# A change to a kernel

A Trainium2 kernel in raw Bass. Each change is traced through the code before it is run; then its result is given, and at the end why.

## The inputs

From the reference program:

~~~python
D_MODEL = 1024
BATCH = 1
SEQ = 1024
DEPTH = 2
DEC_BATCH = 8
DEC_SEQ = 8
PAST_LEN = 256
PAGE_SIZE = 128
N_A = DEPTH // 2
N_B = DEPTH - N_A
RET_HEADS = 8
RET_DK = D_MODEL // RET_HEADS
RET_DV = 2 * RET_DK
RET_QK_W = RET_HEADS * RET_DK
RET_V_W = RET_HEADS * RET_DV
RET_IN_W = 2 * RET_QK_W + 2 * RET_V_W
RET_CHUNK = 128
ROPE_BASE = 10000.0
SB_HEADS = 16
SB_DH = D_MODEL // SB_HEADS
SB_W = SB_HEADS * SB_DH
SB_IN_W = 2 * SB_W
SB_QBLOCK = 128
SB_BIAS_INIT = -6.0
EPS = 1e-6
kernel_name = "yoco_retention_stickbreaking_step"
F32 = jnp.float32
_drawn_inputs = setup_inputs
def setup_inputs(seed: int = 0) -> dict:
    key = jax.random.key(seed)
    ks = jax.random.split(key, 24)
    n_pages = PAST_LEN // PAGE_SIZE
    n_used = DEC_BATCH * n_pages
    n_pool = n_used + max(n_used // 4, 1)
    nrm = jax.random.normal
    page_table = jax.random.permutation(ks[0], n_pool)[:n_used].reshape(DEC_BATCH, n_pages).astype(jnp.int32)
    return {
        "x_prompt": nrm(ks[1], (BATCH, SEQ, D_MODEL), F32),
        "x_sample": nrm(ks[2], (DEC_BATCH, DEC_SEQ, D_MODEL), F32),
        "state_ret": 0.1 * nrm(ks[3], (N_A, DEC_BATCH, RET_HEADS, RET_DK, RET_DV), F32),
        "cache_k": nrm(ks[4], (n_pool, PAGE_SIZE, SB_HEADS, SB_DH), F32),
        "cache_v": nrm(ks[5], (n_pool, PAGE_SIZE, SB_HEADS, SB_DH), F32),
        "page_table": page_table,
        "c_prompt": nrm(ks[6], (BATCH, D_MODEL), F32),
        "c_sample": nrm(ks[7], (DEC_BATCH, D_MODEL), F32),
        "ada_w": nrm(ks[8], (DEPTH, D_MODEL, 3 * D_MODEL), F32) * D_MODEL ** -0.5,
        "ada_b": 0.01 * nrm(ks[9], (DEPTH, 3 * D_MODEL), F32),
        "norm_g": 1.0 + 0.05 * nrm(ks[10], (DEPTH, D_MODEL), F32),
        "ret_w_in": nrm(ks[11], (N_A, D_MODEL, RET_IN_W), F32) * D_MODEL ** -0.5,
        "ret_norm_g": 1.0 + 0.05 * nrm(ks[12], (N_A, RET_V_W), F32),
        "ret_w_out": nrm(ks[13], (N_A, RET_V_W, D_MODEL), F32) * RET_V_W ** -0.5,
        "kv_norm_g": 1.0 + 0.05 * nrm(ks[14], (D_MODEL,), F32),
        "w_kv": nrm(ks[15], (D_MODEL, 2 * SB_W), F32) * D_MODEL ** -0.5,
        "sb_q_g": 1.0 + 0.05 * nrm(ks[16], (N_B, SB_DH), F32),
        "sb_k_g": 1.0 + 0.05 * nrm(ks[17], (SB_DH,), F32),
        "sb_w_in": nrm(ks[18], (N_B, D_MODEL, SB_IN_W), F32) * D_MODEL ** -0.5,
        "sb_w_out": nrm(ks[19], (N_B, SB_W, D_MODEL), F32) * SB_W ** -0.5,
        "sb_bias": SB_BIAS_INIT + 0.5 * nrm(ks[20], (N_B, SB_HEADS), F32),
    }
def setup_inputs(seed=0):
    import zlib
    import numpy as np
    out = dict(_drawn_inputs(seed))
    spreads = {}
    factors = {'ret_norm_g': 2.675, 'sb_q_g': 42.999, 'sb_bias': 5.026}
    for name, (base, spread) in spreads.items():
        noise = np.random.default_rng([zlib.crc32(name.encode()), seed]).standard_normal(out[name].shape)
        drawn = base * np.exp(spread * noise) if base else spread * noise
        out[name] = __import__('jax').numpy.asarray(drawn.astype(out[name].dtype))
    for name, factor in factors.items():
        out[name] = (out[name] * factor).astype(out[name].dtype)
    return out
~~~

## The kernel

This version passes the check below. Parts that the changes do not touch are left out, as marked.

~~~python
import math
from contextlib import ExitStack
import concourse.bass as bass
from concourse import mybir
from concourse.alu_op_type import AluOpType as ALU
ACT = mybir.ActivationFunctionType
AX = mybir.AxisListType
F32 = mybir.dt.float32
F32R = mybir.dt.float32r
I32 = mybir.dt.int32
P = 128
D = 1024
KD = D // P
SEQ = 1024
NPT = SEQ // P
# ... lines 16 to 23 left out
DK, DV = 128, 256
AH = 16
# ... lines 26 to 57 left out
def build_program(nc, t_in, t_out):
    ctx = ExitStack()
    with ctx:
        persist = Persistent(nc, ctx, t_in)
        banks = ExitStack()
        at = nc.sbuf_base
        with ExitStack() as joined:
# ... lines 65 to 75 left out
            with ExitStack() as middle:
                pairs = PairBuffers(nc)
# ... lines 78 to 83 left out
                shared_kv_and_queries(nc, t_in, t_out, persist, x, rated, proj, pairs, kq_stored, handed, block, kq_sem)
# ... lines 85 to 87 left out
        attention(nc, t_in, t_out, persist, proj, first, sa, held, pairs, kq_stored, late, late_sem)
        output(nc, t_in, t_out, persist, first, sa, held)
class Persistent:
    def __init__(self, nc, ctx, t_in):
        def sb(name, shape, dt=F32):
            return ctx.enter_context(nc.sbuf_tensor(name, shape, dt))
# ... lines 94 to 96 left out
        gate_at = nc.sbuf_base
        self.gate = sb("gate", [NC, 2, D])
# ... lines 99 to 117 left out
        at = -(-nc.sbuf_base // 32) * 32
# ... lines 119 to 128 left out
        self.at = at = at_top(nc, 2 * KD * (QKV + DV) * 4)
# ... lines 130 to 141 left out
def opening(nc, t_in, ps, h, head):
    ctx = ExitStack()
    with ctx:
        def sb(name, shape, dt=F32):
            return ctx.enter_context(nc.sbuf_tensor(f"op_{name}", shape, dt))
# ... lines 147 to 156 left out
        bias = sb("bias", [P, NB])
# ... lines 158 to 193 left out
        def _(pool):
# ... lines 195 to 198 left out
            nc.gpsimd.memset(bias[:], 0.0).then_inc(bias_cleared, 1)
            pool.wait_ge(bias_cleared, 1)
            for c in range(CGS):
                pool.dma_start(bias[GW * c:GW * c + NC, :], t_in["ada_b"][0:1, c * NB:(c + 1) * NB].to_broadcast([NC, NB])).then_inc(bias_loaded, 16)
            for t in range(2, NT):
                load_tile(t)
            for l in range(2):
                pool.dma_start(ps.gate[:, l, :], t_in["ada_b"][l:l + 1, 2 * D:3 * D].to_broadcast([NC, D])).then_inc(bias_loaded, 16)
            pool.dma_start(ps.k_gain[:], t_in["sb_k_g"].rearrange("(o n) -> o n", o=1).to_broadcast([P, DH])).then_inc(bias_loaded, 16)
            pool.dma_start(ps.q_gain[:], t_in["sb_q_g"].to_broadcast([P, DH])).then_inc(bias_loaded, 16)
            pool.wait_ge(bias_loaded, 16 * (CGS + 4))
        @block.scalar
        def _(act):
            act.wait_ge(loaded, 96)
            nc.scalar.activation(cond_act[:], cond[:], ACT.Silu).then_inc(act_done, 1)
            for t in range(NT):
# ... lines 215 to 222 left out
                nc.scalar.activation(root[0:r, t:t + 1], ss[0:r, t:t + 1], ACT.Sqrt, scale=1.0 / D, bias=ps.eps[0:r]).then_inc(rooted, 1)
# ... lines 224 to 260 left out
        def _(dve):
# ... lines 262 to 269 left out
            def scale(t):
# ... lines 271 to 276 left out
                nc.vector.tensor_scalar(xn[0:r, t % 2, :], x_rows[0:r, t, :], rstd[0:r, t:t + 1], None, ALU.mult).then_inc(scaled, 1)
# ... lines 278 to 298 left out
            nc.vector.tensor_tensor(mod[:], acc[:, 0, :], bias[:], ALU.add).then_inc(added, 1)
# ... lines 300 to 310 left out
def tile_preparation(nc, ps, sem, sets, x, xn, full, squares, small, tr, proj, xn_free, h_free):
# ... lines 312 to 321 left out
    def act_slot(act, n, s):
# ... lines 323 to 331 left out
        if n == 0 and s in unrated:
# ... lines 333 to 337 left out
            nc.scalar.activation(root[0:r, s:s + 1], ss[0:r, s:s + 1], ACT.Sqrt, scale=1.0 / D,
                                 bias=ps.eps[0:r]).then_inc(rooted, 1)
# ... lines 340 to 355 left out
    def dve_slot(dve, n, s):
        t = s - 2
        if here(n, t):
# ... lines 359 to 367 left out
            else:
                each = [P, KD, DB, DS]
                cols = full[:, q % 2, :, 0:NS].rearrange("p k (b i) -> p k b i", b=DB)
                nc.vector.tensor_tensor(cols, tr(q)[:, :, 0:NS].rearrange("p k (b i) -> p k b i", b=DB),
                                        ps.gain[:, sets[n], :, 1:NC].unsqueeze(3).to_broadcast(each),
                                        ALU.mult).then_inc(sample_scaled, 1)
# ... lines 374 to 386 left out
def product(nc, dst, h_hi, h_lo, w_hi, w_lo, t, before=None):
# ... lines 388 to 422 left out
def retention_heads(nc, t_in, t_out, ps, h_in, w_of, first, ahead, block, sem):
    ctx = ExitStack()
    with ctx:
        def sb(name, shape, dt=F32):
            return ctx.enter_context(nc.sbuf_tensor(f"rt_{name}", shape, dt))
# ... lines 428 to 474 left out
        consts = sem("consts")
# ... lines 476 to 512 left out
        def _(sp):
            sp.dma_start(cos[:], t_in["rope_cos"]).then_inc(consts, 16)
            sp.dma_start(sin[:], t_in["rope_sin"]).then_inc(consts, 16)
            sp.dma_start(tables[:], t_in["decays"]).then_inc(consts, 16)
            sp.dma_start(causal[:], t_in["causal"]).then_inc(consts, 16)
            sp.dma_start(own_rows[:], t_in["own_rows"]).then_inc(consts, 16)
# ... lines 519 to 539 left out
            sp.dma_start(ps.gates[0], ps.gate[:, 0, :]).then_inc(gates_stored, 16)
# ... lines 541 to 578 left out
        def _(pe):
# ... lines 580 to 599 left out
            def attend(h, t):
                r = rows(t)
                pe.wait_ge(masked, after(h, t))
                pe.wait_ge(o_taken, freed(h, t, 1))
                if t == NPT:
                    pe.wait_ge(old_loaded, (h + 1) * 16)
                    pe.wait_ge(k_own_s, h + 1)
                    for i in range(2):
                        for c in range(4):
                            b, tokens = 4 * (c % 2) + 2 * (c // 2) + i, slice(32 * (c % 2), 32 * (c % 2) + 32)
                            nc.tensor.matmul(out[32 * c:32 * (c + 1), 0, 0:DV], q_diag[:, b, tokens], old[:, b, :], start=i == 0,
                                             stop=i == 1 and c >= 2, tile_position=(0, 32 * c))
                elif t > 0:
                    pe.wait_ge(state_ready, after(h, t - 1))
                    nc.tensor.matmul(out[0:r, 0, 0:DV], qk_t[:, t % R, 0, :], state[:], start=True, stop=False)
                last = nc.tensor.matmul(out[0:r, 0, 0:DV], probs[0:r, t % R, 0:r], v[0:r, t % R, :], start=t == 0, stop=True)
                if t < NPT:
                    pe.wait_ge(state_ready, freed(h, t, 1) if t else h * NT + CR)
                    last = nc.tensor.matmul(st[:, 0, 0:DV], rot[0:r, t % R, 1, :], v[0:r, t % R, :], start=True, stop=True)
                else:
                    pe.wait_ge(state_ready, after(h, NPT - 1))
                    pe.wait_ge(taken, after(h, NPT))
                    for i in range(2):
                        for g in range(4):
                            dst = (acc[:, 0], st[:, 0], acc[:, 1], tr[:, 0])[g]
                            part = slice(32 * g, 32 * (g + 1))
                            last = nc.tensor.matmul(dst[:, i * DV:(i + 1) * DV], k_own[part, i, :], v[part, t % R, :],
                                                    start=i == 0, stop=True, skip_group_check=True, tile_position=(32 * g, 0))
                last.then_inc(attended, 1)
# ... lines 629 to 728 left out
        def _(act):
# ... lines 730 to 776 left out
            def head(h, last, opens=False):
# ... lines 778 to 789 left out
                for t in range(NT):
                    if t < 3:
                        take_o(h, NT + t - 3)
                    if t == 3:
                        act.wait_ge(inverted, h + 1)
                        act.wait_ge(o_taken, after(h, NPT))
                        nc.scalar.activation(root[:], ss[:], ACT.Sqrt, scale=1.0 / DV, bias=ps.eps[:]).then_inc(rooted, 1)
# ... lines 797 to 822 left out
            def fill_x(part, k):
                cols = slice(part * 2 * P, (part + 1) * 2 * P)
                nc.scalar.activation(h_raw[:, k, cols], h_raw[:, k, cols], ACT.Identity, scale=ps.gain[:, 0, k, 0:1],
                                     bias=ps.shift[:, 0, k, 0:1]).then_inc(h_full, 1)
# ... lines 827 to 839 left out
            act.wait_ge(consts, 80)
# ... lines 841 to 846 left out
        def _(dve):
# ... lines 848 to 866 left out
            def modulate_samples():
                each = [P, KD, DB, DS]
                cols = h_raw_s[:].rearrange("p k (b i) -> p k b i", b=DB)
                nc.vector.tensor_tensor(cols, cols, ps.gain[:, 0, :, 1:NC].unsqueeze(3).to_broadcast(each), ALU.mult).then_inc(sample_scaled, 1)
                nc.vector.memset(ss[:], 1.0).then_inc(cleared, 1)
                dve.wait_ge(sample_scaled, 1)
                nc.vector.tensor_tensor(cols, cols, ps.shift[:, 0, :, 1:NC].unsqueeze(3).to_broadcast(each), ALU.add).then_inc(sample_full, 1)
# ... lines 874 to 880 left out
            def gate_part(h):
                dve.wait_ge(gate_made, h + 2)
                for c in range(4):
                    gate = ps.gate[:, 0, c * DV:(c + 1) * DV]
# ... lines 885 to 901 left out
            def mask(h, t):
# ... lines 903 to 905 left out
                nc.vector.tensor_tensor(probs[0:r, t % R, 0:r], sc[0:r, 0, 0:r], table, ALU.mult).then_inc(masked, 1)
# ... lines 907 to 918 left out
            def update(h, t):
                decay = tables[:, 0 if t < NPT else 1, 2, bass.ds(h, 1)]
                dve.wait_ge(attended, after(h, t))
                if t == 0:
                    dve.wait_ge(state_free, h + 1)
                    nc.vector.tensor_scalar(state[:], st[:, 0, 0:DV], decay, None, ALU.mult).then_inc(state_ready, 1)
                elif t < NPT:
# ... lines 926 to 928 left out
                    nc.vector.tensor_scalar(state[:], state_sum[:], decay, None, ALU.mult).then_inc(state_ready, 1)
                else:
# ... lines 931 to 938 left out
                    nc.vector.tensor_scalar(new[:], new[:], decay, None, ALU.mult).then_inc(new_ready, 1)
# ... lines 940 to 955 left out
            def rate(h, t):
                if t < NPT:
                    nc.vector.tensor_scalar(o[:, t, :], o[:, t, :], rstd[:, t:t + 1], None, ALU.mult).then_inc(rated, 1)
                    return
                dve.wait_ge(taken_g, h * GATES + 3)
                nc.vector.scalar_tensor_tensor(o[0:NS, t, :], o[0:NS, t, :], rstd[0:NS, t:t + 1], g_s, ALU.mult, ALU.mult).then_inc(rated, 1)
# ... lines 962 to 1046 left out
            dve.wait_ge(consts, 80)
# ... lines 1048 to 1055 left out
    def __init__(self, u, heads, c0, n, first, last, b=None):
        self.u, self.heads, self.c0, self.n, self.first, self.last, self.b = u, heads, c0, n, first, last, b
        self.scans = max(1, len(heads))
        self.wide = n * self.scans
        self.closes = heads[-1:] != (0,)
class SampleBuffers:
# ... lines 1062 to 1066 left out
    def __init__(self, nc, at):
        HP, NK, GR, GW, RING = self.HP, self.NK, self.GR, self.GW, self.RING
        def sb(name, shape, dt=F32):
            nonlocal at
            made = nc.alloc_sbuf_tensor_at(f"sa_{name}", shape, dt, offset=at)
            at += -(-4 * math.prod(shape[1:]) // 32) * 32
            return made
# ... lines 1074 to 1080 left out
        self.bias = sb("bias", [P, 2])
# ... lines 1082 to 1091 left out
        assert at <= nc.sbuf_top - KD * NB * 4
        self.k_pages = sb("k_pages", [P, RING, NPG, D])
        assert at <= nc.sbuf_top
# ... lines 1095 to 1097 left out
class PairBuffers:
    def __init__(self, nc):
        self.at = at = -(-nc.sbuf_base // 32) * 32
        def sb(name, shape, dt=F32):
            nonlocal at
            made = nc.alloc_sbuf_tensor_at(f"pa_{name}", shape, dt, offset=at)
            at += -(-4 * math.prod(shape[1:]) // 32) * 32
            return made
        self.parts = nc.alloc_sbuf_tensor_at("kq_parts_q", [P, 2, 2, NB // P, P], F32R, offset=at)
        self.k_t = sb("k_t0", [P, 2, SEQ], F32R)
        self.q_hi = sb("q_hi0", [P, 2, SEQ], F32R)
# ... lines 1109 to 1115 stand in the diff
        self.g_out = sb("g_out", [P, 2, NB])
        self.end = at
HEAD_LOADS = 12
# ... lines 1119 to 1128 left out
class Held:
    FIRST = NPT // 2
    LOADED = KD - 1
    def __init__(self, nc, sa, pairs, z):
        self.z = z
        self.at = pairs.at
        self.w_hi = nc.alloc_sbuf_tensor_at("ao_w_hi0", [P, KD, NB], F32R, offset=pairs.at)
        assert pairs.gates_at >= pairs.at + KD * NB * 4
        assert DB * sa.HP * sa.GW >= 2 * D
        self.gate_p = nc.alloc_sbuf_tensor_at("ao_gate_p", [P, D], F32, offset=sa.q_diag_at)
        self.gate_s = nc.alloc_sbuf_tensor_at("ao_gate_s", [NS, D], F32, offset=sa.q_diag_at + D * 4)
        self.scaled = nc.alloc_sbuf_tensor_at("ao_scaled", [P, 2, NB], F32, offset=pairs.gates_at)
        at = pairs.gates_at + SEQ * 4
        self.own_raw = nc.alloc_sbuf_tensor_at("ao_own_raw", [P, SEQ], F32, offset=at)
        self.own_lo = nc.alloc_sbuf_tensor_at("ao_own_lo", [P, SEQ], F32R, offset=at)
        self.a_hi = nc.alloc_sbuf_tensor_at("ao_a_hi", [P, NPT, KD, P], F32R, offset=pairs.queries_at)
        at = pairs.queries_at + KD * SEQ * 4
# ... lines 1146 to 1152 left out
def attention(nc, t_in, t_out, ps, proj, first, sa, held, pairs, kq_stored, ctx, sem):
    with ctx:
        def sb(name, shape, dt=F32):
            return ctx.enter_context(nc.sbuf_tensor(f"pa_{name}", shape, dt))
        PAIRS = AH // 2
        UNITS = PAIRS * NPT
# ... lines 1159 to 1161 left out
        pieces = []
        for u in range(UNITS):
            wide = (where(u)[1] + 1) * P
            spans = [(NB, wide - NB), (0, NB)] if wide > NB else [(0, wide)]
            for n, (c0, cols) in enumerate(spans):
                for heads in [(0, 1)] if cols <= NB // 2 else [(0,), (1,)]:
                    pieces.append(Piece(u, heads, c0, cols, n == 0, n == len(spans) - 1))
        HALF = len(pieces) // 2
        at = HALF + 13 - 9
        for b in range(DB):
            at += 9
            while not pieces[at - 1].closes:
                at += 1
            pieces.insert(at, Piece(None, (), 0, sa.NK, False, False, b))
        NPC = len(pieces)
        sample_at = [p for p in range(NPC) if pieces[p].b is not None]
        HP, NK, GR, GW, RING = sa.HP, sa.NK, sa.GR, sa.GW, sa.RING
        begins = [min(p for p in range(NPC) if pieces[p].u == u) for u in range(UNITS)]
        ends = [max(p for p in range(NPC) if pieces[p].u == u) for u in range(UNITS)]
        def sums_done(p):
            return len([n for n in range(p + 1) if pieces[n].closes])
        def read_by_sums(p):
            return sums_done(p if pieces[p].closes else p + 1)
        def scans_done(p):
            return sum(pieces[n].scans for n in range(p + 1))
        def in_small(p):
            pair, t = where(pieces[p].u)
            return t == pair % 2
        def key_column(p):
            end = 2 * P if in_small(p) else SEQ
            return end - (where(pieces[p].u)[1] + 1) * P + pieces[p].c0
        def keys_read(p):
            return [(in_small(p), hh, key_column(p) + 1, key_column(p) + pieces[p].n + 1) for hh in pieces[p].heads]
        def keys_written(p):
            return [(in_small(p), hh, key_column(p), key_column(p) + pieces[p].n) for hh in pieces[p].heads]
        def last_reader(p):
            if pieces[p].b is not None:
# ... lines 1199 to 1205 stand in the diff
        head_rows, bias = pairs.head_rows, pairs.bias
        w_t = sb("w_t", [P, WR, NB])
        v2 = sb("v2", [P, 2, NPT, 2 * DH])
        k_t = [pairs.k_t, sb("k_t1", [P, 2, SEQ], F32R)]
        q_hi = [pairs.q_hi, sb("q_hi1", [P, 2, SEQ], F32R)]
        q_lo = [pairs.q_lo, sb("q_lo1", [P, 2, SEQ], F32R)]
        take_after = sb("take", [P, TR - 4, NB])
        keep = sb("keep", [P, KR, NB])
        after_key = sb("after_key", [P, 2, SEQ + 8])
        after_small = sb("after_small", [P, 2, 2 * P + 8])
        assert nc.sbuf_base <= proj.kept
        def after(p):
            return after_small if in_small(p) else after_key
        def take(p):
            return ps.take[:, p % TR] if p % TR < 4 else take_after[:, p % TR - 4]
# ... lines 1221 to 1255 left out
        G_END = min(p for p in range(NPC) if steps_done_at(p) == [NT - 1])
        assert G_END + 4 < HALF
        taken_slots = set()
# ... lines 1259 to 1266 left out
        new_slots = {p: n for n, p in enumerate(free_slots(HALF - 6, 3))}
        page_slots = {}
        for b in range(DB):
            ready = max(sample_at[b - 2] + 2 if b >= 2 else 0, max(page_slots, default=max(new_slots) + 1) + 1)
# ... lines 1271 to 1279 stand in the diff
            turns += [("page", page_slots[p])] if p in page_slots else []
            turns += [("weights", p - LAG)] if p >= LAG else []
        turn_of = {what: n for n, what in enumerate(turns)}
# ... lines 1283 to 1296 left out
                engine.wait_ge(sa_ready, 1)
        def wait_taken(engine, p):
            if on_vector(p):
# ... lines 1300 to 1305 stand in the diff
            for n, count in enumerate(KQ_STORES):
                engine.wait_ge(kq_stored[n], 16 * count)
        v_rows = t_out["v_prompt"][0].rearrange("(t p) h d -> p t (h d)", p=P)
        @block.sync
        def _(sp):
            def load_pair(pair):
                if pair >= 2:
                    sp.wait_ge(scored, ends[NPT * (pair - 1) - 1] + 1)
                load_heads(sp, ps, pair, k_t[pair % 2], q_hi[pair % 2], q_lo[pair % 2], heads_loaded[pair % 2])
            def load_v(pair):
                if pair >= 2:
                    sp.wait_ge(attended, sums_done(ends[NPT * (pair - 1) - 1]))
                src = v_rows[:, :, pair * 2 * DH:(pair + 1) * 2 * DH]
                sp.dma_start(v2[:, pair % 2], src).then_inc(loaded["v"][pair % 2], 16)
            def load_g(pair):
                if pair >= 2:
                    sp.wait_ge(stored[pair % 2], 16 * (pair // 2))
                if pair == PAIRS // 2:
# ... lines 1324 to 1326 left out
            def load_samples():
                sp.dma_start(sa.pages[:], t_in["page_table"].rearrange("b (o n) -> o (b n)", o=1)).then_inc(pages_s, 16)
                for n, src in enumerate((ps.q_rows[SEQ:SEQ + NS, :], t_out["k_sample"].rearrange("b i h d -> (b i) (h d)"),
# ... lines 1330 to 1332 left out
                sp.dma_start(sa.bias_col[:], t_in["sb_bias"].rearrange("o (h u) -> (o h) u", u=1)).then_inc(inputs_s, 16)
# ... lines 1334 to 1344 left out
            def load_values(b):
                if b >= RING:
                    sp.wait_ge(attended, sums_done(sample_at[b - RING]))
                for n in range(NPG):
                    sa.load_page(sp, t_in, "cache_v", sa.v_pages[:, b % RING, n, :], b * NPG + n, v_page_s[b % RING])
            kq_landed(sp)
            load_v(0)
            load_g(0)
# ... lines 1353 to 1359 stand in the diff
                at = pieces[p]
                if p in turned_at and turned_at[p] + RING < DB:
                    load_keys(turned_at[p] + RING)
# ... lines 1363 to 1365 left out
                if at.b is None and p == begins[at.u] and at.u % NPT == 0 and 0 < at.u // NPT < PAIRS - 1:
                    load_pair(at.u // NPT + 1)
                if p in v_slots:
                    load_v(v_slots[p])
# ... lines 1370 to 1375 left out
                for b in range(RING, DB):
                    if p == sample_at[b - RING] + LAG + 3:
# ... lines 1378 to 1382 left out
            for n in range(2):
                sp.wait_ge(stored[n], 16 * len(range(n, PAIRS - 1, 2)))
# ... lines 1385 to 1390 left out
        def _(pool):
# ... lines 1392 to 1403 left out
            def weigh(p):
# ... lines 1405 to 1417 left out
                nc.gpsimd.tensor_tensor(own, own, later, ALU.mult).then_inc(weighed, 1)
# ... lines 1419 to 1429 left out
            for n in range(2):
                pool.wait_ge(stored[n], 16 * len(range(n, PAIRS - 1, 2)))
                pool.wait_ge(g_stored[n], 16 * len(range(n, NT, 2)))
        @block.tensor
        def _(pe):
# ... lines 1435 to 1455 left out
            def score(p):
# ... lines 1457 to 1474 left out
                for i, hh in enumerate(at.heads):
# ... lines 1476 to 1479 left out
            def turn_w(p):
                n = pieces[p].wide
                pe.wait_ge(weighed, p + 1)
                wait_turning(pe, "weights", p)
                dst = turning("weights", p)
                for b in range(n // P):
                    last = nc.tensor.transpose(dst[:, b * P:(b + 1) * P], take(p)[:, b * P:(b + 1) * P], ps.ident[:])
                if pieces[p].b is not None:
                    last = nc.tensor.transpose(dst[0:NS, NPG * P:(NPG + 1) * P], take(p)[:, PAST:NK], ps.ident[:])
                last.then_inc(w_turned, 1)
            def attend(p):
                at = pieces[p]
                wait_taken(pe, p)
# ... lines 1493 to 1500 stand in the diff
                if at.first and at.u % 4 == 0 and at.u >= NPT:
                    pe.wait_ge(out_taken, at.u // 4 - 1)
                if at.u % NPT == 0 and at.first:
                    pe.wait_ge(loaded["v"][pair % 2], 16 * (pair // 2 + 1))
                blocks = at.n // P
                for b in range(blocks):
                    for hh in range(2):
                        values = v2[:, pair % 2, at.c0 // P + b, hh * DH:(hh + 1) * DH]
                        if len(at.heads) == 2:
                            weights = w_t[:, p % WR, (hh * blocks + b) * P:(hh * blocks + b + 1) * P]
                        else:
                            weights = w_t[:, (p - 1 + hh) % WR, b * P:(b + 1) * P]
                        last = nc.tensor.matmul(out[hh * DH:(hh + 1) * DH, at.u // 4 % 2, t % 4 * P:(t % 4 + 1) * P], values,
                                                weights, start=at.first and b == 0, stop=at.last and b == blocks - 1,
                                                tile_position=(0, hh * DH))
                last.then_inc(attended, 1)
            def attend_sample(p, b):
# ... lines 1518 to 1523 left out
                for n in range(NPG + 1):
                    for j in range(GR):
                        cols = slice(W * j, W * (j + 1))
                        keys = w_t[:, p % WR, n * P + GW * j:n * P + GW * (j + 1)]
# ... lines 1528 to 1559 left out
            for p in range(NPC):
                if p + 1 < NPC:
                    score(p + 1)
                if p in new_slots:
                    turn_new(new_slots[p])
                if p in page_slots:
                    turn_pages(*page_slots[p])
# ... lines 1567 to 1583 stand in the diff
            pe.wait_ge(sticks, NPC)
            t = held.FIRST
            for k in range(KD):
# ... lines 1587 to 1597 left out
        def _(act):
            def stick(p):
                at = pieces[p]
                act.wait_ge(scored, p + 1)
                if p >= KR:
                    act.wait_ge(scanned, scans_done(p - KR))
                if p >= TR:
                    act.wait_ge(w_turned, p - TR + 1)
                signals = (remains, sticks)
                for part, dst in enumerate((keep[:, p % KR], take(p))):
                    for i in range(at.scans):
                        if at.b is not None:
                            shift = sa.bias[:, 1 - part:2 - part]
                        else:
                            head = 2 * where(at.u)[0] + at.heads[i]
                            shift = bias[:, 1 - part, head:head + 1]
# ... lines 1614 to 1616 left out
            def take_w(p):
                at = pieces[p]
                if on_vector(p):
                    return
                act.wait_ge(w_turned, p + 1)
                if p >= WR:
                    act.wait_ge(attended, read_by_sums(p - WR))
                n = at.wide if at.b is None else PAST
                last = nc.scalar.copy(w_t[:, p % WR, 0:n], turning("weights", p)[:, 0:n])
                if at.b is not None:
                    cols = slice(PAST, PAST + P)
                    last = nc.scalar.copy(w_t[0:NS, p % WR, cols], turning("weights", p)[0:NS, cols])
                last.then_inc(w_taken_a, 1)
# ... lines 1630 to 1655 left out
            stick(0)
            for p in range(NPC):
                if p == sample_at[0]:
# ... lines 1659 to 1673 stand in the diff
                nc.scalar.copy(held.hi(t)[:, held.LOADED], held.own_raw[:, t * P:(t + 1) * P]).then_inc(a_hi_s, 1)
            act.wait_ge(ahead_loaded, 16 * (NPT - held.FIRST))
            act.wait_ge(out_taken, 2 * PAIRS - 1)
# ... lines 1677 to 1684 left out
        def _(dve):
# ... lines 1686 to 1690 left out
            def scan(p):
                at, n = pieces[p], pieces[p].n
# ... lines 1693 to 1695 left out
                if last_reader(p) is not None:
                    dve.wait_ge(weighed, last_reader(p) + 1)
                k = keep[:, p % KR, 0:n]
                if at.b is not None:
                    dve.wait_ge(sticks, p + 1)
                    seq, own = sa.hidden[:, :, at.b, :], slice(PAST, NK)
                    nc.vector.tensor_tensor(take(p)[:, own], take(p)[:, own], seq[:, 1], ALU.mult).then_inc(hid, 1)
                    nc.vector.tensor_tensor(keep[:, p % KR, own], keep[:, p % KR, own], seq[:, 0], ALU.max).then_inc(hid, 1)
# ... lines 1704 to 1708 left out
                for i, hh in enumerate(at.heads):
# ... lines 1710 to 1714 left out
                    nc.vector.tensor_tensor_scan(ring[:, c0:c0 + n][:, ::-1], k[:, ::-1], opening, seed, ALU.mult, join).then_inc(scanned, 1)
            def take_w(p):
                n = pieces[p].wide
                if not on_vector(p):
                    return
                dve.wait_ge(w_turned, p + 1)
                if p >= WR:
                    dve.wait_ge(attended, read_by_sums(p - WR))
                nc.vector.tensor_copy(w_t[:, p % WR, 0:n], turning("weights", p)[:, 0:n]).then_inc(w_taken_v, 1)
            def ready_samples():
                dve.wait_ge(made, NT)
                nc.vector.memset(sa.after_key[:], 1.0).then_inc(cleared, 1)
                dve.wait_ge(new_turned, 3)
                nc.vector.tensor_copy(sa.bias[:, 0:1], turning("new", 2)[:, 0:1])
                nc.vector.tensor_scalar(sa.bias[:, 1:2], turning("new", 2)[:, 0:1], -1.0, None, ALU.mult).then_inc(sa_ready, 1)
                dve.wait_ge(sa_ready, 1)
                dve.wait_ge(new_taken, 1)
                dve.wait_ge(cleared, 2)
                for hh in range(2):
                    part = slice(hh * DH, (hh + 1) * DH)
                    for e in range(2):
                        flat = sa.q_diag[part].rearrange("p b k c -> p (b k c)")[:, e * GW + e * 2 * DS + hh * DS:]
                        dst = bass.AP(flat.tensor, flat.offset, [list(flat.ap[0]), [HP * GW, DB], [2 * GW, GR], [1, DS]])
                        src = sa.q_t[part].rearrange("p (j e) (b i) -> p b e j i", e=2, b=DB)[:, :, e]
                        last = nc.vector.tensor_copy(dst, src)
                    last.then_inc(placed, 1)
            def own_heads(b):
                dve.wait_ge(attended, sums_done(sample_at[b]))
                if b >= 2:
                    dve.wait_ge(folded, b - 1)
                nc.vector.tensor_tensor(sa.o_own[:, b % 2], acc[:, 0, 0:GR * DH].rearrange("p (a d) -> p a d", a=GR),
                                        sa.own_block[:].unsqueeze(2).to_broadcast([P, GR, DH]), ALU.mult).then_inc(owned, 1)
            def gate_sample(b):
# ... lines 1748 to 1753 left out
                nc.vector.tensor_tensor(by_pair(sa.o_t), acc[:, 0, W:W + 2 * GW].rearrange("p (e j i) -> p e j i", e=2, j=GR),
                                        by_pair(sa.g_t), ALU.mult).then_inc(s_gated, 1)
            def gate(u):
                pair, t = where(u)
                dve.wait_ge(attended, sums_done(ends[u]))
                if u % NPT < 4:
                    dve.wait_ge(loaded["g"][pair % 2], 16 * (pair // 2 + 1))
                own = g_t[:, pair % 2, t // 4 * NB:(t // 4 + 1) * NB]
                dst = held.own_raw[:, t // 4 * NB:(t // 4 + 1) * NB] if pair == PAIRS - 1 else own
                nc.vector.tensor_tensor(dst, out[:, u // 4 % 2, :], own, ALU.mult).then_inc(out_taken, 1)
# ... lines 1764 to 1772 stand in the diff
                    dve.wait_ge(g_stored[0], 16 * (NPT // 2))
                    nc.vector.tensor_copy(y, acc[0:NS, 0, :]).then_inc(upper, 1)
# ... lines 1775 to 1777 left out
                    nc.vector.tensor_tensor(y, y, opened_s, ALU.mult).then_inc(s_opened, 1)
# ... lines 1779 to 1781 left out
                nc.vector.tensor_tensor(own, acc[:, 0, :], own, ALU.mult).then_inc(g_ready, 1)
            def take_gates():
                dve.wait_ge(s_turned, 1)
                nc.vector.tensor_copy(gates_s, acc[:, 0, 0:4 * NS]).then_inc(g_ready, 1)
            kq_landed(dve)
            dve.wait_ge(prepared, 4)
# ... lines 1788 to 1803 stand in the diff
                    gate_sample(sample_before(p, LAG + 4))
# ... lines 1805 to 1811 stand in the diff
                cols, hi = slice(t * P, (t + 1) * P), held.hi(t)
                nc.vector.tensor_tensor(held.lo[:, t - held.FIRST], held.raw[:, t - held.FIRST],
                                        hi[:, 0:held.LOADED].bitcast(F32), ALU.subtract)
# ... lines 1815 to 1827 left out
def retained_out(nc, t_in, ps, first, x, rated, proj, ahead, kept, block, sem):
    ctx = ExitStack()
    with ctx:
        def sb(name, shape, dt=F32):
            return ctx.enter_context(nc.sbuf_tensor(f"ro_{name}", shape, dt))
# ... lines 1833 to 1938 left out
        def _(act):
            def rate(i):
# ... lines 1941 to 1949 left out
                nc.scalar.activation(root[0:r, t:t + 1], ss[0:r, t:t + 1], ACT.Sqrt, scale=1.0 / D, bias=ps.eps[0:r]).then_inc(rooted, 1)
# ... lines 1951 to 1990 left out
        def _(dve):
# ... lines 1992 to 2016 left out
            def add(s):
# ... lines 2018 to 2025 left out
                if t < NPT:
                    xs = x[:, t, cols]
                    nc.vector.tensor_tensor(scaled[:, s % 2, :], bank(s), gate_p[:, cols], ALU.mult).then_inc(scaled_s, 1)
# ... lines 2029 to 2078 left out
def shared_kv_and_queries(nc, t_in, t_out, ps, x, rated, proj, pairs, kq_stored, handed, block, sem):
    ctx = ExitStack()
    with ctx:
        def sb(name, shape, dt=F32):
            return ctx.enter_context(nc.sbuf_tensor(f"kq_{name}", shape, dt))
# ... lines 2084 to 2174 left out
        x_stored, gates_stored, consts = sem("x_stored"), sem("gates_stored"), sem("consts")
# ... lines 2176 to 2180 left out
        def _(sp):
# ... lines 2182 to 2187 left out
            for c, (w, n, _, _, _) in enumerate(chunks):
# ... lines 2189 to 2192 left out
                if c == SWITCH + 1:
                    sp.wait_ge(mod_ready, 1)
                    sp.dma_start(ps.gates[1], ps.gate[:, 1, :]).then_inc(gates_stored, 16)
# ... lines 2196 to 2204 left out
                elif c == 3:
# ... lines 2206 to 2208 left out
                    sp.dma_start(full_flat[0:NC, 0:2 * D], t_in["ada_b"][1:2, 0:2 * D].to_broadcast([NC, 2 * D])).then_inc(bias_loaded, 16)
            sp.wait_ge(x_stored, 32)
            sp.wait_ge(gates_stored, 16)
# ... lines 2212 to 2218 stand in the diff
            sp.wait_ge(heads_loaded, 16 * HEAD_LOADS)
            sp.wait_ge(taken, len(steps))
            t = steps[-1][1]
            sp.dma_start(gates_to(t), out[:, (len(steps) - 1) % 2, :]).then_inc(last_stored, 16)
        @block.tensor
        def _(pe):
# ... lines 2225 to 2238 left out
            for s, (c, t) in enumerate(steps):
# ... lines 2240 to 2284 left out
        def _(act):
# ... lines 2286 to 2291 left out
            for s, (c, t) in enumerate(steps):
# ... lines 2293 to 2298 left out
                if chunks[c][2] is not None:
# ... lines 2300 to 2311 left out
                    nc.scalar.activation(root[0:r, m % 2, :], ss[0:r, m % 2, :], ACT.Sqrt, scale=1.0 / DH,
                                         bias=ps.eps[0:r]).then_inc(rooted, 1)
# ... lines 2314 to 2330 left out
        def _(dve):
# ... lines 2332 to 2337 left out
            for s, (c, t) in enumerate(steps):
# ... lines 2339 to 2356 left out
                if chunks[c][2] is not None:
# ... lines 2358 to 2365 left out
                    nc.vector.tensor_tensor(heads(squares, m), heads(y, m), rstd[0:r, m % 2, :].unsqueeze(2).to_broadcast([r, HC, DH]),
                                            ALU.mult).then_inc(own, 1)
                    dve.wait_ge(own, 2 * m + 2)
                    out_free(dve, s)
                    nc.vector.tensor_tensor(heads(out, s), heads(squares, m), head_gain[0:r].unsqueeze(1).to_broadcast([r, HC, DH]),
                                            ALU.mult).then_inc(ready, 1)
                    dve.sem_inc(normed, 1)
                m = turned_at(s)
                if m is not None:
# ... lines 2375 to 2377 left out
                if s == ADA_ADD:
                    dve.wait_ge(ada_used, ADA_STEPS)
                    dve.wait_ge(bias_loaded, 16)
                    for n in range(2 * CG):
# ... lines 2382 to 2385 left out
                        if mid < c1:
                            gate = ps.gate[:, 1, mid - 2 * D:c1 - 2 * D]
                            last = nc.vector.tensor_tensor(gate, src[:, mid - c0:CW], gate, ALU.add)
                    last.then_inc(mod_added, 1)
                if s == ADA_ADD + 2:
# ... lines 2391 to 2393 left out
                    nc.vector.scalar_tensor_tensor(ps.gain[:, 2, :, :], m[:, 1], 1.0, ps.norm_g[:].unsqueeze(2).to_broadcast([P, KD, NC]),
                                                   ALU.add, ALU.mult).then_inc(mod_ready, 1)
                    dve.wait_ge(mod_ready, 1)
                if 3 <= t < 3 + SPLITS and c + 1 < len(chunks):
# ... lines 2398 to 2405 stand in the diff
                pool.wait_ge(parts_lo, m + 1)
                c, t = steps[s]
                to = (ps.k_cols if c in K_CHUNKS else ps.q_cols)[chunks[c][1] % 2, :, :, t * P:(t + 1) * P].rearrange("e p c -> p e c")
                pool.dma_start(to, parts_of(m).rearrange("p n d c -> p (n d) c").bitcast(F32)).then_inc(parts_stored[2 if m < K_TURNS else m % 2], 16)
            for s, (c, t) in enumerate(steps[:-1]):
# ... lines 2411 to 2413 left out
                if turned_at(s) is not None:
# ... lines 2415 to 2417 left out
                if head_gain is not None:
# ... lines 2419 to 2436 left out
def load_gates(sp, rows_of, gate_p, gate_s, loaded):
    sp.dma_start(gate_p[:], rows_of[0:1, :].to_broadcast([P, D])).then_inc(loaded, 16)
    for b in range(DB):
        sp.dma_start(gate_s[b * DS:(b + 1) * DS, :], rows_of[b + 1:b + 2, :].to_broadcast([DS, D])).then_inc(loaded, 16)
# ... lines 2441 to 2448 left out
        at = at_top(nc, KT * NB * 4)
# ... lines 2450 to 2455 left out
    at = nc.sbuf_base
# ... lines 2457 to 2464 left out
        at = at_top(nc, 2 * NS * KD * 4 + 2 * SEQ * KD * 4 + 4 * KD * NB * 4)
        self.at = at
# ... lines 2467 to 2509 left out
        last = nc.tensor.matmul(dst, hi, w_lo, start=False, stop=t == NPT and k == KD - 1)
# ... lines 2511 to 2516 left out
def output(nc, t_in, t_out, ps, first, sa, held):
    ctx = ExitStack()
    with ctx:
        def sb(name, shape, dt=F32):
            return ctx.enter_context(nc.sbuf_tensor(f"ao_{name}", shape, dt))
# ... lines 2522 to 2619 left out
        def _(dve):
# ... lines 2621 to 2633 left out
            def add(s):
# ... lines 2635 to 2640 left out
                if t < NPT:
                    xs = x[:, t, cols]
                    nc.vector.tensor_tensor(scaled[:, s % 2, :], bank(s), gate_p[:, cols], ALU.mult).then_inc(scaled_s, 1)
# ... lines 2644 to 2732 left out
    t_in = {name: nc.dram_tensor("in_" + name, a.shape, mybir.dt.from_np(a.dtype), kind="ExternalInput").ap()
            for name, a in arrays.items()}
# ... lines 2735 to 2738 left out
~~~

## The check

Each version is built for the chip and then run in the instruction-level simulator with its race detector on. The run must end, and the outputs must be finite and agree with the reference within bounds. A version can fail by a data race, a semaphore race, a deadlock, NaN or inf, wrong values, a read of memory that it has not written, or a refusal by the build. The simulator fills memory that was never written with NaN and refuses most reads of bytes that still belong to an earlier tile.

## Change 1, to the kernel above

~~~diff
--- before.py
+++ after.py
@@ -1109,7 +1109,6 @@
         self.gates_at = at
         self.g_t = sb("g_t", [P, 2, SEQ])
         self.head_rows = sb("head_rows", [AH, P])
-        self.bias_row = sb("bias_row", [P, AH])
         self.bias = sb("bias", [P, 2, AH])
         self.queries_at = at
         self.q_lo = sb("q_lo0", [P, 2, SEQ], F32R)
@@ -1199,7 +1198,7 @@
                 return max([q for q in range(p) if pieces[q].b is not None], default=None)
             return max([q for q in range(p) if pieces[q].b is None for (*h, a, b) in keys_read(q)
                         for (*g, c, d) in keys_written(p) if h == g and a < d and c < b], default=None)
-        LAG, TR, WR, KR = 3, 5, 4, 3
+        LAG, TR, WR, KR = 3, 5, 5, 3
         sb("pairs", [P, (pairs.end - pairs.at) // 4])
         assert nc.sbuf_base == pairs.end
         g_out, g_t = pairs.g_out, pairs.g_t
@@ -1271,9 +1270,21 @@
             for q, p in enumerate(free_slots(ready, 4)):
                 page_slots[p] = (b, q)
                 assert p < sample_at[b] - 1, (b, p, sample_at)
+        batches, held_back = {}, []
+        for p, at in enumerate(pieces):
+            if at.b is not None and held_back:
+                batches[held_back[-1] + LAG + 1] = held_back
+                held_back = []
+            if at.closes:
+                held_back = held_back + [p]
+            if at.b is not None or len(held_back) == 2 or at.closes and at.last and at.u % 4 == 3:
+                batches[p + LAG + 1] = held_back
+                held_back = []
+        turned_between = set(page_slots) | set(new_slots)
         def on_vector(p):
-            at = pieces[p]
-            return at.b is None and p % 3 == 0
+            if pieces[p].b is not None:
+                return False
+            return p == batches.get(p + LAG + 1, [None])[-1] or p + LAG in turned_between or p + LAG + 1 in turned_between
         turns = []
         for p in range(NPC + LAG):
             turns += [("new", new_slots[p])] if p in new_slots else []
@@ -1300,6 +1311,9 @@
                 engine.wait_ge(w_taken_v, len([n for n in range(p + 1) if on_vector(n)]))
             else:
                 engine.wait_ge(w_taken_a, len([n for n in range(p + 1) if not on_vector(n)]))
+        attend_step = {p: step for step, batch in batches.items() for p in batch}
+        gate_step = {attend_step[ends[u]] + 1: u for u in range(3, UNITS, 4)}
+        assert len(attend_step) == sums_done(NPC - 1) and len(gate_step) == UNITS // 4
         def sample_before(p, lag):
             return pieces[p - lag].b if p >= lag else None
         def kq_landed(engine):
@@ -1353,7 +1367,7 @@
             load_pair(1)
             load_v(1)
             load_g(1)
-            v_slots = {ends[NPT * pair - 1] + 4: pair + 1 for pair in range(1, PAIRS - 1)}
+            v_slots = {ends[NPT * pair - 1] + 5: pair + 1 for pair in range(1, PAIRS - 1)}
             g_slots = {ends[NPT * pair - 1] + 8: pair + 1 for pair in range(1, PAIRS - 1)}
             turned_at = {max(p for p in page_slots if page_slots[p][0] == b) + 1: b for b in range(DB)}
             for p in range(NPC):
@@ -1493,8 +1507,6 @@
                 if at.b is not None:
                     attend_sample(p, at.b)
                     return
-                if not at.closes:
-                    return
                 if len(at.heads) == 1:
                     wait_taken(pe, p - 1)
                 pair, t = where(at.u)
@@ -1567,17 +1579,18 @@
                 project(slices_before(p, 0), slices_before(p, 1))
                 if p >= LAG:
                     turn_w(p - LAG)
-                if p >= LAG + 1:
-                    attend(p - LAG - 1)
+                for q in batches.get(p, ()):
+                    attend(q)
                 project(slices_before(p, 1), slices_before(p + 1, 0))
                 if p == G_END + 2:
                     turn_gates()
                 if sample_before(p, LAG + 3) is not None:
                     fold(sample_before(p, LAG + 3))
-            for p in range(NPC, NPC + LAG):
-                turn_w(p - LAG)
-                attend(p - LAG - 1)
-            attend(NPC - 1)
+            for p in range(NPC, NPC + LAG + 1):
+                if p < NPC + LAG:
+                    turn_w(p - LAG)
+                for q in batches.get(p, ()):
+                    attend(q)
             pe.wait_ge(next_loaded, 16)
             pe.wait_ge(ahead_loaded, 16 * (NPT - held.FIRST))
             pe.wait_ge(out_taken, 2 * PAIRS - 1)
@@ -1659,15 +1672,17 @@
                     act.wait_ge(sa_ready, 1)
                 if p:
                     stick(p)
+                if p > LAG and pieces[p - LAG - 1].b is None:
+                    take_w(p - LAG - 1)
                 if p in new_slots and new_slots[p] < 2:
                     take_new(new_slots[p])
                 if p in page_slots:
                     take_pages(*page_slots[p])
-                if p >= LAG:
+                if p >= LAG and pieces[p - LAG].b is not None:
                     take_w(p - LAG)
                 for t in steps_done_at(p):
                     open_gates(t)
-            for p in range(NPC - LAG, NPC):
+            for p in range(NPC - LAG - 1, NPC):
                 take_w(p)
             def split_a(t):
                 nc.scalar.copy(held.hi(t)[:, 0:held.LOADED], held.raw[:, t - held.FIRST])
@@ -1764,9 +1779,9 @@
                 if u % NPT == NPT - 1:
                     dve.wait_ge(out_taken, u // 4 + 1)
                     dve.sem_inc(gated, 1)
-            def gate_at(p):
-                if pieces[p].u is not None and p == ends[pieces[p].u] and pieces[p].u % 4 == 3:
-                    gate(pieces[p].u)
+            def gate_at(step):
+                if step in gate_step:
+                    gate(gate_step[step])
             def finish_gates(t):
                 if t == NPT:
                     dve.wait_ge(made, NT)
@@ -1788,16 +1803,15 @@
             for p in range(NPC):
                 if p:
                     scan(p - 1)
+                if p - 1 in new_slots and new_slots[p - 1] == 2:
+                    ready_samples()
                 if p >= LAG:
                     take_w(p - LAG)
-                if p >= LAG + 2:
-                    gate_at(p - LAG - 2)
+                gate_at(p)
                 for t in steps_done_at(p):
                     finish_gates(t)
                 if p == G_END + 3:
                     take_gates()
-                if p - 1 in new_slots and new_slots[p - 1] == 2:
-                    ready_samples()
                 if sample_before(p, LAG + 2) is not None:
                     own_heads(sample_before(p, LAG + 2))
                 if sample_before(p, LAG + 4) is not None:
@@ -1805,7 +1819,7 @@
             scan(NPC - 1)
             for p in range(NPC - LAG, NPC):
                 take_w(p)
-            for p in range(NPC - LAG - 2, NPC):
+            for p in range(NPC, NPC + LAG + 3):
                 gate_at(p)
             def rest_a(t):
                 dve.wait_ge(a_hi_s, t - held.FIRST)
@@ -2212,7 +2226,7 @@
             sp.wait_ge(parts_stored[2], 16 * K_TURNS)
             for n in range(2):
                 sp.wait_ge(parts_stored[n], 16 * NPT // 2)
-            sp.dma_start(pairs.bias_row[:], t_in["sb_bias"].to_broadcast([P, AH])).then_inc(consts, 16)
+            sp.dma_start(pairs.bias[:, 0], t_in["sb_bias"].to_broadcast([P, AH])).then_inc(consts, 16)
             for n in range(2):
                 sp.wait_ge(parts_stored[n], 16 * len(Q_CHUNKS) * NPT // 2)
             load_heads(sp, ps, 0, pairs.k_t, pairs.q_hi, pairs.q_lo, heads_loaded)
@@ -2398,8 +2412,7 @@
                     split(c + 1, t - 3)
                 if c == GATES and t == AHEAD_AT:
                     dve.wait_ge(consts, 16)
-                    nc.vector.tensor_copy(pairs.bias[:, 0], pairs.bias_row[:])
-                    nc.vector.tensor_scalar(pairs.bias[:, 1], pairs.bias_row[:], -1.0, None, ALU.mult)
+                    nc.vector.tensor_scalar(pairs.bias[:, 1], pairs.bias[:, 0], -1.0, None, ALU.mult)
         @block.gpsimd
         def _(pool):
             def store_parts(s, m):
~~~

### Trace

1. The hunks, in order.
- `PairBuffers`: `bias_row` (64 bytes per partition) goes; `bias`, `queries_at`, `q_lo0`, `g_out` and `end` move.
- `WR` 4→5: the `w_t` ring gains one [P, 512] slot.
- New `batches`, `held_back`, `turned_between`; `on_vector` is redefined, so `w_taken_v` and `w_taken_a` split differently.
- `attend_step` and `gate_step` are added with asserts.
- `v_slots` keys move from +4 to +5.
- PE: the non-closing return is removed; attends run by batch, also in the tail.
- Scalar: ordinary `take_w` runs one step later, before page takes; samples stay at `p - LAG`.
- Vector: `ready_samples` moves before `take_w`; gates follow `gate_step`; the tail range changes.
- The bias DMA targets `pairs.bias[:, 0]`; Vector only negates it into `bias[:, 1]`.

2. Bias placement. `bias` takes the offset that `bias_row` had. Thus `bias[:, 0]` is exactly the 64 bytes the old DMA wrote, and `bias[:, 1]` is the old `bias[:, 0]`, which Vector wrote at this same point. `AH` is 16, so the destination is [P, 16], matching `to_broadcast([P, AH])`. `dve.wait_ge(consts, 16)` precedes the negation, so the DMA has landed in full. `stick` reads `bias[:, 1 - part, head:head + 1]`: part 0 gets the negative, part 1 the original, as before. Negating SBUF to SBUF is legal on VectorE. The Vector instruction that writes `bias[:, 1]` follows the DMA wait, so whatever orders it before `stick` also orders the DMA. This closes.

3. Space. `w_t` grows 5·512·4 − 4·512·4 = 2048 bytes, and the pair region shrinks 64, a net 1984 bytes. The limit is `assert nc.sbuf_base <= proj.kept`, whose value is left out, so no total can be formed. It stays a risk rather than a finding.

4. Overlays through `Held`. From `queries_at`, `a_hi` covers 32768 bytes. Before: `q_lo0` 0–8192, `g_out` –12288, `w_t` –20480, `v2` –28672, then 4096 of `k_t1`. After: `w_t` –22528, `v2` –30720, then 2048 of `k_t1`. The same buffers are covered, and later overlays shift over the same key, query, take and keep family. Is there a late write of `held.hi(t)` over `w_t` slots still read by the last attends? The mapping in `hi` and the lines after `act.wait_ge(out_taken, 2 * PAIRS - 1)` are left out, so this cannot be decided from the printed code.

5. Piece counts. For t = 0..7 the pieces are 1, 1, 2, 2, 3, 3, 4, 4, hence 20 per pair, 160 in all, and NPC = 168 with 8 samples. Closers are heads (1,), (0, 1) or a sample, since `() != (0,)`. Consecutive closers are at most two pieces apart. A sample goes only behind a closing piece, so a (0,), (1,) couple is never split.

6. Batches. A batch ends at its last closer L and gets key L + 4. A sample first flushes a waiting closer under that closer's own key, then forms its own batch. The flush on `at.u % 4 == 3` keeps a batch inside one output group, and unit 63 flushes the tail. Every closer appears once, in order, so `attended` keeps the count that `sums_done` uses. Both asserts hold: 16 distinct gate steps, each `ends[u] + 5`, where the old gate also sat.

7. Does removing the non-closing return call `attend` for half a couple? Batches contain only closers. The closer waits for itself and runs `wait_taken(pe, p - 1)` when it has one head. Slots `(p - 1 + hh) % WR` match the writers' `p % WR`.

8. Is ring depth 5 enough? The widest batch is L−3, L−2, L−1, L, read at PE step L+4. A Vector take of L+1 at step L+4 reuses L−4, which belongs to an earlier batch. A take of L+2 reuses L−3 and waits `attended` through `read_by_sums(L-3)`; Vector reaches it at step L+5, after PE step L+4. Scalar reaches takes one step later still. Slots close without a cycle.

9. Can an attend wait on a take that waits on it? L is on Vector, taken at step L+3. Other members are taken by Scalar by step (L−1)+4 = L+3. PE attends at L+4. A sample is taken by Scalar at sample+3 and attended at sample+4. Each wait points to an earlier step.

10. The turning ring, with its slot count left out; the tight case is two slots. Ordinary W(p), at step p+3, follows W(p−2), which Scalar takes at step p+2. With a page at step s: the page follows W(s−5), taken by step s−1. W(s−3) follows W(s−4), which the new `on_vector` puts on Vector at s−1, or, if it is a sample, Scalar takes at s−1. W(s−2) follows the page, taken by Scalar at s. W(s−1) follows W(s−3), put on Vector at s. Pages at s and s+1 also close: the second follows the first, taken at s, and W(s−2) follows W(s−3).

11. New slot 2 is taken by Vector. At step s+1, `take_w(s - 2)` may need W(s−2), which needs that slot freed through `sa_ready`. If `take_w` came first on Vector, the two would wait for ever. The moved `ready_samples` precedes it. Its `new_turned` 3 comes from PE step s, `new_taken` from earlier Scalar steps, and `made` from gate steps before `G_END + 4 < HALF`. It closes.

12. First, middle and last trips on Scalar. At p = 4 it takes piece 0. With sample q, step q+3 calls `take_w` for q−1 then q, and step q+4 skips q. The loop ends with ordinary piece 163; the tail calls `take_w` for 164..167. Would a sample at 164 be taken twice? The last position is 84 + 72 plus at most 8 adjustments, 164 only if all eight occur. But `gate_sample` runs within the loop at sample+7, so every sample needs to be at most 160 for the unchanged Vector work to be issued. A passing base supports that.

13. Gates and PSUM banks. `gate(u)` runs at Vector step ends[u]+5 and waits `attended` from PE step ends[u]+4, whose last piece Vector takes at ends[u]+3. The next user of that `out` bank is two groups later and waits `out_taken`. Only one group writes a bank at a time, and batching keeps start and stop order, so bits cleared by a start belong to completed columns. The Trainium skill says a start clears the bank's bits over the quadrants written, not the data. Final gate: 167+5 = 172, inside range(168, 174).

14. `v_slots` at ends+5 waits for attends issued at ends+4. The waited unit is the previous user of that `v2` half. It neither overwrites live values nor demands a future step; the next pair's first attend still waits `loaded["v"]`.

15. PE tail: steps 168, 169 and 170 turn 165, 166 and 167; step 171 attends the final batch. Nothing remains afterwards. `stick` keeps `TR` = 5 and its `w_turned` wait, so the take ring is unchanged.

16. Weighing. The riskiest new access is a take into the five-slot `w_t` while a batch still reads it; `attended, read_by_sums(p - WR)` closes it, and the step order shows no cycle. What remains is the unseen space limit and the unseen end-of-attention overlay waits. The forecast is a pass.

Verdict before the run: it passes the check (chance of passing: 77 in 100).

### Result

The version passed the check. It also gave the right result on a Trainium2 chip.

## Why change 1 passed

A near version deadlocked:

~~~text
DeadlockException: Deadlock detected!
simulate(): machine quiescent with 22 timeline(s) still parked — deadlock:
  Core 0: PE waits for DVE, DVE waits for PE.
  The program has branches, so an instruction said to be still to come may never run.
  Core 0: PE is stuck at I-11060 (Matmult, kernel.py:1500): pa_sa_ready (Sem141) is 0 and must be >= 1. DVE I-14476 (TensorScalarPtr, kernel.py:1744) would add 1, but comes 4 instructions after I-14470, where DVE is stuck.
[cut]
~~~

From that version to this one:

~~~diff
--- before.py
+++ after.py
@@ -1804,4 +1804,6 @@
                 if p:
                     scan(p - 1)
+                if p - 1 in new_slots and new_slots[p - 1] == 2:
+                    ready_samples()
                 if p >= LAG:
                     take_w(p - LAG)
@@ -1811,6 +1813,4 @@
                 if p == G_END + 3:
                     take_gates()
-                if p - 1 in new_slots and new_slots[p - 1] == 2:
-                    ready_samples()
                 if sample_before(p, LAG + 2) is not None:
                     own_heads(sample_before(p, LAG + 2))
~~~

The change could most easily have broken where Vector reads new slot 2 of the turning ring. `ready_samples` runs at step s+1, where s is that slot's step. `take_w(p - LAG)` in the same step handles piece s−2. PE must turn that piece before it can be copied, and `wait_turning` has PE wait on `sa_ready`, which `ready_samples` increments.

The line that keeps it right is the `ready_samples()` call standing above `take_w`. The near version differs only there: its call came after `take_w`, `gate_at(p)`, `finish_gates` and `take_gates`. Its message says that PE is stuck at I-11060 with `pa_sa_ready` at 0, and that DVE I-14476 would add 1 but comes 4 instructions after I-14470, where DVE is stuck. The message does not give the line of I-14470; it is likely in `take_w`, at the wait on `w_turned` or the copy, since DVE "waits for" PE.

The base also called `take_w` first. There `on_vector` was `p % 3 == 0`, so likely piece s−2 was on Scalar, which did not hold up Vector; `free_slots` is left out, so this is not confirmed. The new `on_vector` puts batch ends and pieces next to turned slots on Vector, so the order began to matter.

The rule comes from the code and the message: an engine's queue must release a ring slot before it waits for work that needs that slot.

The trace in hindsight. Step 11 decided it: it names the exact cycle that the near version shows. One step is false. Step 8 says "Scalar reaches takes one step later still"; for a sample Scalar takes at `p - LAG`, so a sample at L+2 is taken at step L+5, level with Vector. The closing wait `read_by_sums(p - WR)` still holds. Step 9 is loose too: it gives a batch's other members to Scalar, but `on_vector` can also put a member next to a turned slot on Vector; such a member is taken one step sooner, so the bound L+3 holds. Step 16 ranks the `w_t` ring as riskiest, while the near version's failure lay at step 11. Steps 3 and 4 rested on left-out lines (the space limit and the mapping in `hi`), and step 10 assumed two ring slots; the result settles the space doubt and shows no overlay race or ring deadlock in the simulated run. The other counts hold when recounted: 160 pieces, NPC 168, net 1984 bytes, final gate at 172.

To carry over. When a change moves copies out of a shared ring to another engine, find each slot released on that engine's queue and check that the release is issued before any copy whose producer needs that slot.
